# A change to a kernel

A Trainium2 kernel in raw Bass. Each change is traced through the code before it is run; then its result is given, and at the end why.

## The inputs

From the reference program:

~~~python
D_MODEL = 1024
BATCH = 1
SEQ = 512
DEPTH = 1
DEC_BATCH = 8
DEC_SEQ = 4
PAST_LEN = 4096
PAGE_SIZE = 128
DN_HEADS = 8
DN_HEAD_DIM = 128
DN_WIDTH = DN_HEADS * DN_HEAD_DIM
QKV_WIDTH = 3 * DN_WIDTH
CONV_WIDTH = 4
DN_CHUNK = 64
POOL_WINDOWS = (2, 4, 8, 16)
POOL_GROUPS = len(POOL_WINDOWS)
POOL_GROUP_DIM = 128
POOL_WIDTH = POOL_GROUPS * POOL_GROUP_DIM
POOL_OUT_GROUP = D_MODEL // POOL_GROUPS
POOL_BUF = max(POOL_WINDOWS) - 1
IN_WIDTH = QKV_WIDTH + 2 * DN_HEADS + DN_WIDTH + POOL_WIDTH + 2 * D_MODEL
PEER_HEADS = 8
PEER_NKEYS = 128
PEER_EXPERTS = PEER_NKEYS * PEER_NKEYS
PEER_TOPK = 16
PEER_KEY_HALF = 128
PEER_TOKEN_BLOCK = 512
EPS = 1e-6
kernel_name = 'hybrid_deltanet_pool_peer_adaln_step'
_drawn_inputs = setup_inputs
def setup_inputs(seed: int = 0) -> dict:
    key = jax.random.key(seed)
    ks = jax.random.split(key, 24)
    f32 = jnp.float32
    D = D_MODEL
    def nrm(k, shape, s):
        return jax.random.normal(k, shape, f32) * s
    return {
        'x_prompt': nrm(ks[0], (BATCH, SEQ, D), 1.0),
        'x_sample': nrm(ks[1], (DEC_BATCH, DEC_SEQ, D), 1.0),
        'c_prompt': nrm(ks[2], (BATCH, D), 1.0),
        'c_sample': nrm(ks[3], (DEC_BATCH, D), 1.0),
        'state_conv': nrm(ks[4], (DEPTH, DEC_BATCH, CONV_WIDTH - 1, QKV_WIDTH), 1.0),
        'state_delta': nrm(ks[5], (DEPTH, DEC_BATCH, DN_HEADS, DN_HEAD_DIM, DN_HEAD_DIM), 0.05),
        'state_pool': nrm(ks[6], (DEPTH, DEC_BATCH, POOL_BUF, POOL_WIDTH), 1.0),
        'w_ada': nrm(ks[7], (DEPTH, D, 6 * D), 0.5 * D ** -0.5),
        'b_ada': nrm(ks[8], (DEPTH, 6 * D), 0.02),
        'norm1_g': 1.0 + nrm(ks[9], (DEPTH, D), 0.02),
        'w_in': nrm(ks[10], (DEPTH, D, IN_WIDTH), D ** -0.5),
        'conv_w': nrm(ks[11], (DEPTH, CONV_WIDTH, QKV_WIDTH), CONV_WIDTH ** -0.5),
        'a_log': jnp.log(jax.random.uniform(ks[12], (DEPTH, DN_HEADS), f32, 1.0, 8.0)),
        'dt_bias': nrm(ks[13], (DEPTH, DN_HEADS), 0.1),
        'dn_norm_g': 1.0 + nrm(ks[14], (DEPTH, DN_HEAD_DIM), 0.02),
        'w_pool': nrm(ks[15], (DEPTH, POOL_GROUPS, POOL_GROUP_DIM, POOL_OUT_GROUP), POOL_GROUP_DIM ** -0.5),
        'pool_scale': 1.0 + nrm(ks[16], (DEPTH, D), 0.1),
        'w_out': nrm(ks[17], (DEPTH, D, D), D ** -0.5),
        'norm2_g': 1.0 + nrm(ks[18], (DEPTH, D), 0.02),
        'w_query': nrm(ks[19], (DEPTH, D, PEER_HEADS * 2 * PEER_KEY_HALF), D ** -0.5),
        'sub_keys': nrm(ks[20], (DEPTH, PEER_HEADS, 2, PEER_NKEYS, PEER_KEY_HALF), PEER_KEY_HALF ** -0.5),
        'expert_u': nrm(ks[21], (DEPTH, PEER_EXPERTS, D), D ** -0.5),
        'expert_v': nrm(ks[22], (DEPTH, PEER_EXPERTS, D), 0.5),
        'final_norm_g': 1.0 + nrm(ks[23], (D,), 0.02),
    }
def setup_inputs(seed=0):
    import zlib
    import numpy as np
    out = dict(_drawn_inputs(seed))
    spreads = {}
    factors = {'state_delta': 3.396,
     'dt_bias': 3.33,
     'dn_norm_g': 8.0,
     'pool_scale': 2.94,
     'norm2_g': 4.54,
     'final_norm_g': 2.91}
    for name, (base, spread) in spreads.items():
        noise = np.random.default_rng([zlib.crc32(name.encode()), seed]).standard_normal(out[name].shape)
        drawn = base * np.exp(spread * noise) if base else spread * noise
        out[name] = __import__('jax').numpy.asarray(drawn.astype(out[name].dtype))
    for name, factor in factors.items():
        out[name] = (out[name] * factor).astype(out[name].dtype)
    return out
~~~

## The kernel

This version passes the check below. Parts that the changes do not touch are left out, as marked.

~~~python
from contextlib import ExitStack
import numpy as np
import concourse.bass as bass
from concourse import mybir
F32 = mybir.dt.float32
F32R = mybir.dt.float32r
U32 = mybir.dt.uint32
ALU = mybir.AluOpType
ACT = mybir.ActivationFunctionType
AX_X = mybir.AxisListType.X
P = 128
D = 1024
KC = D // P
TP = 512
NSEQ, LS = 8, 4
TS = NSEQ * LS
NT = TP + TS
HN = NT // 2
NG = 1 + NSEQ
H = 8
CW = 4
NC = TP // P
TT = NC + 1
# ... lines 24 to 26 left out
CB = CW - 1 + TP + NSEQ * SEG_C
CY = CB - (CW - 1)
# ... lines 29 to 36 left out
N_Z, N_GA, N_POOL, N_GB = 8, 8, 4, 8
# ... lines 38 to 40 left out
C_GB = C_POOL + N_POOL
C_QKV = C_GB + N_GB
# ... lines 43 to 52 left out
NLV = 6
# ... lines 54 to 95 left out
class Chunk:
    def __init__(self, base, off=0, per=0, i=0):
        k = base + off
        self.slot = k % 2
        self.turn = (k // 2) if per == 0 else i * (per // 2) + (k // 2)
        self.n = k if per == 0 else i * per + k
        self.make = lambda d: Chunk(base, off + d, per, i)
    def __add__(self, d):
        return self.make(d)
class Steps:
    def __init__(self, eng, sem, before=0):
        self.eng, self.sem, self.before, self.n = eng, sem, before, 0
    def __call__(self, ins):
        ins.then_inc(self.sem, 1)
        self.n += 1
    def settle(self):
        self.eng.wait_ge(self.sem, self.before + self.n)
def build(nc, x_in, c_in, vec_in, cst_in, wba_in, ada_in, stream_in, v_in, conv_in, pool_in, delta_in,
          wpool_in, keys_in, y_out, conv_out, delta_p_out, delta_s_out, pool_out):
    with ExitStack() as ctx:
        def sb(name, shape, dt=F32, stack=ctx):
            return stack.enter_context(nc.sbuf_tensor(name, shape, dt))
        names = set()
        def sem(name):
            assert name not in names
            names.add(name)
            lasting = name in LASTING
            s = nc.alloc_semaphore(name)
            if not lasting:
                phase_sems.append(s)
            return s
# ... lines 127 to 137 left out
        eps = sb("eps", [P, 1])
# ... lines 139 to 142 left out
        def v_(name):
            return vec[:, VEC[name][0]:VEC[name][1]]
        def c_(name, rows=P):
            return cst[0:rows, CST[name][0]:CST[name][1]]
        ident, ones, ut, iota = c_("ident"), c_("ones"), c_("ut"), c_("iota")
        def level(n, rows=P):
# ... lines 149 to 151 left out
        GRAW, BETA, GCUM, ETAIL, ETOT, NBEG = range(6)
# ... lines 153 to 166 left out
        with ExitStack() as st:
            zg = sb("zg", [P, KC, NT], stack=st)
            mixed = sb("mixed", [P, KC, NT], stack=st)
# ... lines 170 to 181 left out
            with ExitStack() as st2:
                cbuf = [sb(f"cbuf{s}", [P, CB], stack=st2) for s in range(2)]
                qkv_h = [sb(f"qkv_h{s}", [P, 3, CB], stack=st2) for s in range(2)]
                qk_sq = sb("qk_sq", [P, 2, CY], stack=st2)
                qk_rs = sb("qk_rs", [P, 2, CY], stack=st2)
                hs = sb("hs", [P, 6, TT], stack=st2)
                decay = sb("decay", [P, TP], stack=st2)
# ... lines 189 to 193 left out
                qk = sb("qk", [P, TP], stack=st2)
                tu = sb("tu", [P, TP], stack=st2)
                ti = sb("ti", [P, TP], stack=st2)
                ap_ = [sb(f"ap_{n}", [P, TP], stack=st2) for n in range(NLV)]
                k_tail = sb("k_tail", [P, TP], stack=st2)
                v_beta = sb("v_beta", [P, TP], stack=st2)
# ... lines 200 to 208 stand in the diff
                kb_s = sb("kb_s", [P, H, TS], stack=st2)
                qe_s = sb("qe_s", [P, H, TS], stack=st2)
# ... lines 211 to 264 left out
        pp = [ctx.enter_context(nc.psum_tensor(f"pp{s}", [P, 2, 512], F32)) for s in range(2)]
        dd = ctx.enter_context(nc.psum_tensor("dd", [P, 4, 512], F32))
# ... lines 267 to 276 left out
        def gate_act(act, s, value):
            act.wait_ge(s, value)
            act.sem_inc(act_gate, 1)
        def gate_dve(dve, s, value):
            dve.wait_ge(s, value)
            dve.sem_inc(dve_gate, 1)
        def gate_pool(pool, s, value):
            pool.wait_ge(s, value)
            pool.sem_inc(pool_gate, 1)
        def load_chunk(sp, k):
# ... lines 287 to 290 left out
            sp.dma_start(w_raw[k.slot][:], src).then_inc(w_landed[k.slot], 16)
        def split_hi(act, k):
            act.wait_ge(w_landed[k.slot], 16 * k.turn + 16)
            act.wait_ge(pp_done[k.slot], k.turn + 1)
            nc.scalar.activation(w_hi[k.slot][:], w_raw[k.slot][:], ACT.Copy).then_inc(w_hi_done, 1)
        def split_lo(dve, k):
            dve.wait_ge(w_hi_done, k.n + 1)
            nc.vector.tensor_tensor(w_lo[k.slot][:], w_raw[k.slot][:], w_hi[k.slot][:].bitcast(F32),
                                    ALU.subtract).then_inc(w_lo_done, 1)
        def product(pe, k, part=range(KC)):
            s = k.slot
            if part[0] == 0:
                pe.wait_ge(w_lo_done, k.n + 1)
                pe.wait_ge(pp_read[s], k.turn + 1)
# ... lines 305 to 313 left out
        def done(eng, k):
            eng.wait_ge(pp_done[k.slot], k.turn + 2)
        def read(eng, k):
            eng.wait_ge(pp_read[k.slot], k.turn + 2)
# ... lines 318 to 352 left out
        with nc.Block() as block:
# ... lines 354 to 367 left out
            def _(pe):
# ... lines 369 to 387 left out
                def turn(n):
                    pe.wait_ge(ada_out, n + 1)
                    first = n < N_ADA1
                    if n == N_ADA1:
                        pe.wait_ge(rt1_done, 1)
                    for m in range(4):
                        at = (4 * (n if first else n - N_ADA1) + m) * NG
                        last = nc.tensor.transpose((pp[1] if first else pp[0])[:, 0 if first else 1, at:at + NG],
                                                   ada_t[0:NG, n % 4, m * P:(m + 1) * P],
                                                   cst[0:NG, CST["ident"][0]:CST["ident"][0] + NG])
                    last.then_inc(ada_turned, 1)
# ... lines 399 to 429 left out
            def _(act):
                a_ = Steps(act, p0_act)
# ... lines 432 to 438 left out
                nc.scalar.activation(halves(rstd1[:]), pp[0][:, :, 0:HN], ACT.Sqrt, bias=eps[:],
                                     scale=1.0 / D).then_inc(rt1_done, 1)
# ... lines 441 to 469 left out
            def _(dve):
# ... lines 471 to 475 left out
                def conditioning(lo, hi, src, aff, sc, g):
                    bias = v_("b_ada")[:, lo:hi].unsqueeze(2).to_broadcast([P, hi - lo, NG])
# ... lines 478 to 523 left out
        with nc.Block() as block:
# ... lines 525 to 553 left out
            def _(act):
                def each(base, n, into, func):
                    with act.Fori(0, n // 2) as i:
                        for o in range(2):
# ... lines 558 to 563 left out
                            nc.scalar.activation(out, pp[k.slot][:, :, 0:HN], func).then_inc(pp_read[k.slot], 1)
# ... lines 565 to 568 left out
                for g in range(N_POOL):
# ... lines 570 to 575 left out
                    nc.scalar.activation(seg, pp[k.slot][:, 1, TP - HN:HN].rearrange("p (s t) -> p s t", s=NSEQ),
                                         ACT.Copy).then_inc(pp_read[k.slot], 1)
                each(C_GB, N_GB, lambda i, o, k: (col(mixed, i, o), None), ACT.Sigmoid)
            @block.vector
            def _(dve):
                st = Steps(dve, p1_dve)
                dve.sem_inc(zg_done, 2)
# ... lines 583 to 590 left out
                with dve.Fori(0, N_GA // 2) as i:
                    for o in range(2):
# ... lines 593 to 596 left out
                        nc.vector.tensor_tensor(z, z, sig[k.slot][:], ALU.mult).then_inc(zg_done, 1)
# ... lines 598 to 639 left out
        out_st = sem("out_st")
        n_out = [0]
# ... lines 642 to 649 stand in the diff
        kk_done, ktr_done, vtr_done, kt_ready, vb_ready, qkm_ready = (
            sem("kk_done"), sem("ktr_done"), sem("vtr_done"), sem("kt_ready"), sem("vb_ready"), sem("qkm_ready"))
        lm_ready, tu_ready, tr_done, ti_ready, a_done, ap_ready, dti_done, dtu_done, ap_zero = (
            sem("lm_ready"), sem("tu_ready"), sem("tr_done"), sem("ti_ready"), sem("a_done"), sem("ap_ready"),
            sem("dti_done"), sem("dtu_done"), sem("ap_zero"))
# ... lines 655 to 662 stand in the diff
            return a.unsqueeze(2).to_broadcast([P, NC, P])
        def b_tile(a):
            return a.unsqueeze(1).to_broadcast([P, NC, P])
        def part(t, n, half):
# ... lines 667 to 682 stand in the diff
        with nc.Block() as block:
            @block.gpsimd
# ... lines 685 to 689 left out
            def _(sp):
# ... lines 691 to 693 left out
                sp.wait_ge(head_done, H)
                sp.dma_start(delta_p_out, s_fin[:]).then_inc(out_st, 16)
                sp.dma_start(conv_out, conv_new[:]).then_inc(out_st, 16)
                sp.dma_start(pool_out, pool_new[:]).then_inc(out_st, 16)
# ... lines 698 to 725 stand in the diff
                    last.then_inc(grow_done, 1)
                    for c in range(NC):
                        last = nc.tensor.matmul(dd[:, 1, c * P:(c + 1) * P], hs[:, BETA, c:c + 1].to_broadcast([P, P]),
# ... lines 729 to 734 stand in the diff
                    beside("beta")
                    pe.wait_ge(kb_ready, hv + 1)
                    for c in range(NC):
# ... lines 738 to 748 stand in the diff
                        t = slice(c * P, (c + 1) * P)
                        last = nc.tensor.transpose(dd[:, 0, t], qkv[:, 1, t], ident)
                    last.then_inc(ktr_done, 1)
                    beside("inverse")
                    pe.wait_ge(tu_ready, (NLV + 1) * hv + 1)
                    for c in range(NC):
                        t = slice(c * P, (c + 1) * P)
                        last = nc.tensor.transpose(dd[:, 2, t], tu[:, t], ident)
                    last.then_inc(tr_done, 1)
                    for n in range(NLV):
# ... lines 759 to 766 stand in the diff
                            last = nc.tensor.matmul(packed(dd[:, 1, o], n), lm[n % 2][:, t], part(ti[:, t], n, 0),
                                                    start=True, stop=True)
                        last.then_inc(a_done, 1)
                        beside(f"level {n}")
                        pe.wait_ge(tu_ready, (NLV + 1) * hv + n + 1)
                        pe.wait_ge(ap_ready, NLV * hv + n + 1)
# ... lines 773 to 779 left out
                        for c in range(NC):
                            t = slice(c * P, (c + 1) * P)
                            o = slice(c * P // 2, (c + 1) * P // 2)
# ... lines 783 to 790 stand in the diff
                            pe.wait_ge(s_ready, NC * hv + c)
                            nc.tensor.matmul(dd[:, 0, t], qkv[:, 1, t], s_run[:, (c - 1) % 2, :], start=True,
# ... lines 793 to 797 left out
                        nc.tensor.matmul(dd[:, 1, t], tu[:, t], (r_new if c else v_beta)[:, t], start=True,
                                         stop=True).then_inc(vn_done, 1)
                        beside(f"scan {c}")
# ... lines 801 to 810 stand in the diff
                    done(act, k)
                    act.wait_ge(conv_done, col + 1)
                    b = cbuf[k.slot]
                    nc.scalar.activation(b[:, CW - 1:CW - 1 + HN], pp[k.slot][:, 0, 0:HN], ACT.Copy)
                    nc.scalar.activation(b[:, CW - 1 + HN:CS0], pp[k.slot][:, 1, 0:TP - HN], ACT.Copy)
                    seg = b[:, CS0:CB].rearrange("p (s t) -> p s t", s=NSEQ)[:, :, CW - 1:SEG_C]
                    nc.scalar.activation(seg, pp[k.slot][:, 1, TP - HN:HN].rearrange("p (s t) -> p s t", s=NSEQ),
# ... lines 818 to 874 stand in the diff
                    for n in range(NLV):
                        act.wait_ge(a_done, NLV * hv + n + 1)
                        nc.scalar.activation(part(ap_[n][:], n, 0), packed(dd[:, 1, 0:TP // 2], n),
                                             ACT.Copy).then_inc(ap_ready, 1)
                        beside(f"level {n}")
                    for c in range(NC):
                        t = slice(c * P, (c + 1) * P)
                        act.wait_ge(vn_done, NC * hv + c + 1)
# ... lines 883 to 904 stand in the diff
                dve.sem_inc(conv_done, 2)
                def conv(st, k, a, par, r, taps):
                    col = 3 * a + r
                    b = cbuf[k.slot]
                    def w(tap):
                        return vec[:, bass.ds(col * CW + (VEC["conv_w"][0] + tap), 1)]
                    y = qkv_h[par][:, r, 0:CY]
                    for tap in taps:
                        if tap == 0:
                            segs = b[:, CS0:CB].rearrange("p (s t) -> p s t", s=NSEQ)
                            old = conv_st[:, bass.ds(col, 1), :, :].rearrange("p a s t -> p (a s) t")
                            new = conv_new[:, bass.ds(col, 1), :, :].rearrange("p a s t -> p (a s) t")
                            gate_dve(dve, pp_read[k.slot], k.turn + 2)
                            st(nc.vector.tensor_copy(segs[:, :, 0:CW - 1], old))
                            st(nc.vector.tensor_copy(new[:, 0:1, :], b[:, CS0 - CW + 1:CS0].unsqueeze(1)))
                            st(nc.vector.tensor_copy(new[:, 1:NG, :], segs[:, :, LS:SEG_C]))
                            st.settle()
                            st(nc.vector.tensor_scalar(y, b[:, 0:CY], w(0), None, ALU.mult))
                            continue
                        st.settle()
                        ins = nc.vector.scalar_tensor_tensor(out=y, in0=b[:, tap:tap + CY], scalar=w(tap), in1=y,
                                                             op0=ALU.mult, op1=ALU.add)
                        if tap < CW - 1:
# ... lines 928 to 964 stand in the diff
                        last = nc.vector.tensor_scalar(decay[:, t], dd[:, 0, t], hs[:, GCUM, c:c + 1], 0.0,
                                                       ALU.subtract, ALU.min)
                    last.then_inc(dmin_done, 1)
# ... lines 968 to 976 stand in the diff
                    st(nc.vector.tensor_tensor(tiles(tu[:]), tiles(lt[:]), b_tile(level(0)), ALU.mult))
# ... lines 978 to 987 stand in the diff
                            nc.vector.tensor_tensor(tiles(lm[(n + 1) % 2][:]), tiles(lt[:]), b_tile(level(n + 2)),
                                                    ALU.mult).then_inc(lm_ready, 1)
                            dve.wait_ge(ti_ready, NLV * hv + n + 1)
                            dve.wait_ge(dti_done, (NLV - 1) * hv + n + 1)
                            nc.vector.tensor_tensor(part(ti[:], n, 0), part(ti[:], n, 0), packed(dd[:, 2, 0:TP // 2], n),
                                                    ALU.subtract).then_inc(ti_ready, 1)
                        dve.wait_ge(tu_ready, (NLV + 1) * hv + n + 1)
                        dve.wait_ge(dtu_done, NLV * hv + n + 1)
                        nc.vector.tensor_tensor(part(tu[:], n, 1), part(tu[:], n, 1), packed(dd[:, 3, 0:TP // 2], n),
                                                ALU.subtract).then_inc(tu_ready, 1)
                        if n == 0:
                            dve.wait_ge(ktr_done, hv + 1)
                            nc.vector.tensor_tensor(tiles(k_tail[:]), tiles(dd[:, 0, :]), b_cols(hs[:, ETAIL, 0:NC]),
                                                    ALU.mult).then_inc(kt_ready, 1)
# ... lines 1002 to 1007 stand in the diff
                        t = slice(c * P, (c + 1) * P)
                        if c:
                            dve.wait_ge(ks_done, (NC - 1) * hv + c)
                            dve.wait_ge(vb_ready, hv + 1)
                            nc.vector.scalar_tensor_tensor(out=r_new[:, t], in0=dd[:, 0, t], scalar=hs[:, NBEG, c:c + 1],
                                                           in1=v_beta[:, t], op0=ALU.mult, op1=ALU.add).then_inc(r_ready, 1)
# ... lines 1014 to 1017 left out
                        if c == 0:
                            nc.vector.tensor_copy(dst, dd[:, 2, t]).then_inc(s_ready, 1)
                        else:
                            if c == NC - 1:
                                dst = s_fin[:, bass.ds(hv, 1), :].rearrange("p a n -> p (a n)")
                            gate_dve(dve, s_ready, NC * hv + c)
                            nc.vector.scalar_tensor_tensor(out=dst, in0=s_run[:, (c - 1) % 2, :],
# ... lines 1025 to 1041 stand in the diff
            "lm", "a", "ap", "du", "kt", "vb", "ks", "ksc", "kst", "r", "vn", "vnc", "o", "osq", "oss", "ors", "km",
            "ds", "snew", "dve", "act", "mix", "kst_read")}
# ... lines 1044 to 1050 left out
        with nc.Block() as block:
# ... lines 1052 to 1068 left out
            def _(pe):
# ... lines 1070 to 1081 left out
                last.then_inc(s3["qk"], 1)
# ... lines 1083 to 1137 left out
                for h in range(H):
# ... lines 1139 to 1144 left out
                    last.then_inc(s3["ds"], 1)
            @block.scalar
            def _(act):
                a_ = Steps(act, s3["act"])
                act.wait_ge(s3["dsub"], 1)
                nc.scalar.activation(eg_s[:], dd[:, 0, 0:H * TS].rearrange("p (h t) -> p h t", h=H),
                                     ACT.Exp).then_inc(s3["egrow"], 1)
                act.wait_ge(s3["dsub"], 2)
                nc.scalar.activation(decay_s[:], decay_s[:], ACT.Exp).then_inc(s3["dexp"], 1)
# ... lines 1154 to 1169 left out
                a_(nc.scalar.activation(ors_s[:], dd[:, 1, 0:H * TS].rearrange("p (h t) -> p h t", h=H), ACT.Sqrt,
                                        bias=eps[:], scale=1.0 / P))
# ... lines 1172 to 1203 left out
                nc.vector.tensor_tensor(tu_s[:], head_tile(cst[0:TS, CST["ident"][0]:CST["ident"][0] + TS]), tu_s[:],
                                        ALU.subtract).then_inc(s3["tu"], 1)
# ... lines 1206 to 1230 left out
                st(nc.vector.scalar_tensor_tensor(out=ors_s[:], in0=ors_s[:], scalar=v_("dn_g"), in1=zg[:, :, TP:NT],
                                                  op0=ALU.mult, op1=ALU.mult))
# ... lines 1233 to 1263 left out
        with nc.Block() as block:
# ... lines 1265 to 1285 left out
            def _(act):
# ... lines 1287 to 1294 left out
                nc.scalar.activation(halves(rstd2[:]), dd[:, 0:2, 0:HN], ACT.Sqrt, bias=eps[:],
                                     scale=1.0 / D).then_inc(rt2_done, 1)
# ... lines 1297 to 1299 left out
            def _(dve):
                split_act(dve, mixed, mix_hi_done, mix_lo_done)
                n_own = 2
# ... lines 1303 to 1392 left out
        with nc.Block() as block:
            @block.scalar
            def _(act):
# ... lines 1396 to 1398 left out
                def evac(u, n):
                    for q in range(n // 4):
                        s, b = (q // NQ) % 2, q // NQ
                        if q % NQ == 0:
                            act.wait_ge(gates_st[s], u * 32 + (16 * (b // 2) + 16))
                        act.wait_ge(quad_done, u * TQ + (q + HOTS + 1))
                        out = gstage[s][:, :, 4 * (q % NQ):4 * (q % NQ) + 4].rearrange("p j t -> p t j")
                        nc.scalar.activation(out, dd[:, q % 4, :].rearrange("p (t j) -> p t j", t=4),
                                             ACT.Copy).then_inc(quad_read, 1)
# ... lines 1408 to 1419 left out
            def _(pe):
# ... lines 1421 to 1430 left out
                def turn(t):
                    pe.wait_ge(trio_ready, t + 1)
                    pe.wait_ge(gcols_ready, t + 1)
                    for n in range(3):
                        last = nc.tensor.transpose(pp[0][:, 0, n * P:(n + 1) * P], trio[:, n, :], ident)
                    last.then_inc(trio_tr, 1)
# ... lines 1437 to 1458 left out
            def _(dve):
# ... lines 1460 to 1462 left out
                n_own = 5 * 2 * H + 1 + 5 * H + 5 + 6 + 2
# ... lines 1464 to 1551 left out
                with dve.Fori(1, TT) as t:
                    take(t - 1)
                    places = [0]
                    def beside():
                        places[0] += 1
                        if 2 < places[0] <= 2 + TQ:
                            hot(t - 1, places[0] - 3)
# ... lines 1559 to 1688 left out
        with nc.Block() as block:
# ... lines 1690 to 1712 left out
            def _(act):
# ... lines 1714 to 1717 left out
                nc.scalar.activation(halves(rstd3[:]), dd[:, 0:2, 0:HN], ACT.Sqrt, bias=eps[:],
                                     scale=1.0 / D).then_inc(rt3_done, 1)
# ... lines 1720 to 1736 left out
def layout(i):
# ... lines 1738 to 1747 left out
    qkv = rows(w_in[:, :qkv_w], 3 * H).reshape(3, H, P, D).transpose(1, 0, 2, 3).reshape(3 * H, P, D)
# ... lines 1749 to 1775 left out
def kernel(**inputs):
# ... lines 1777 to 1789 left out
    conv = r["out_conv"].reshape(P, H, 3, NG, CW - 1).transpose(3, 4, 2, 1, 0).reshape(NG, CW - 1, 3 * D)
# ... lines 1791 to 1795 left out
~~~

## The check

Each version is built for the chip and then run in the instruction-level simulator with its race detector on. The run must end, and the outputs must be finite and agree with the reference within bounds. A version can fail by a data race, a semaphore race, a deadlock, NaN or inf, wrong values, a read of memory that it has not written, or a refusal by the build. The simulator fills memory that was never written with NaN and refuses most reads of bytes that still belong to an earlier tile.

## Change 1, to the kernel above

~~~diff
--- before.py
+++ after.py
@@ -200,9 +200,9 @@
                 v_new = sb("v_new", [P, TP], stack=st2)
                 r_new = sb("r_new", [P, TP], stack=st2)
                 s_run = sb("s_run", [P, 2, P], stack=st2)
+                o_sb = sb("o_sb", [P, TP], stack=st2)
                 o_sq = sb("o_sq", [P, TP], stack=st2)
                 o_rs = sb("o_rs", [P, TP], stack=st2)
-                o_t = sb("o_t", [P, TP], stack=st2)
             with ExitStack() as st2:
                 s_s = sb("s_s", [P, H, NSEQ, P], stack=st2)
                 eg_s = sb("eg_s", [P, H, TS], stack=st2)
@@ -642,8 +642,9 @@
         s_ld = sem("s_ld")
         conv_done = sem("conv_done")
         head_done = sem("head_done")
-        silu_done, sq_done, ss_done, rs_done, qk_ready = (
-            sem("silu_done"), sem("sq_done"), sem("ss_done"), sem("rs_done"), sem("qk_ready"))
+        silu_qk_done, silu_v_done, sq_done, ss_done, ss_read, rs_done, qk_ready = (
+            sem("silu_qk_done"), sem("silu_v_done"), sem("sq_done"), sem("ss_done"), sem("ss_read"), sem("rs_done"),
+            sem("qk_ready"))
         hs_ready, grow_done, brow_done, egrow_done, dmin_done, dexp_done, kb_ready, qe_ready = (
             sem("hs_ready"), sem("grow_done"), sem("brow_done"), sem("egrow_done"), sem("dmin_done"),
             sem("dexp_done"), sem("kb_ready"), sem("qe_ready"))
@@ -655,8 +656,9 @@
         ks_done, r_ready, vn_done, vn_ready, o_done, ds_done, s_ready = (
             sem("ks_done"), sem("r_ready"), sem("vn_done"), sem("vn_ready"), sem("o_done"), sem("ds_done"),
             sem("s_ready"))
-        osq_done, oss_done, ors_done, o_read = sem("osq_done"), sem("oss_done"), sem("ors_done"), sem("o_read")
-        p2_dve, p2_act = sem("p2_dve"), sem("p2_act")
+        o_copied, osq_done, oss_done, ors_log, ors_done = (
+            sem("o_copied"), sem("osq_done"), sem("oss_done"), sem("ors_log"), sem("ors_done"))
+        p2_dve, p2_out = sem("p2_dve"), sem("p2_out")
         def tiles(t):
             return t.rearrange("p (c n) -> p c n", c=NC)
         def b_cols(a):
@@ -667,16 +669,22 @@
             return t.rearrange("p (b two s) -> p b two s", two=2, s=2 << n)[:, :, half, :]
         def packed(t, n):
             return t.rearrange("p (b s) -> p b s", s=2 << n)
-        def heads_in_turn(eng, first, turn):
+        def heads_in_turn(eng, first, turn, finish):
             def chunks(i, head):
                 return [Chunk(C_QKV, 3 * head + r, 6, i) for r in range(3)]
-            first([Chunk(C_QKV, r) for r in range(3)])
+            zero, one_ = chunks(0, 0), chunks(0, 1)
+            first(zero)
+            turn(0, 0, zero[2], one_)
             with eng.Fori(0, H // 2 - 1) as i:
-                turn(2 * i, 0, chunks(i, 1))
-                turn(2 * i + 1, 1, chunks(i, 2))
-            turn(H - 2, 0, chunks(H // 2 - 1, 1))
-            turn(H - 1, 1, None)
-        PIECES = {"norm": 6, "beta": 4, "inverse": 6, **{f"level {n}": 1 for n in range(NLV)}, "scan 0": 2}
+                own, nxt, after = chunks(i, 1), chunks(i, 2), chunks(i, 3)
+                turn(2 * i + 1, 1, own[2], nxt)
+                turn(2 * i + 2, 0, nxt[2], after)
+            turn(H - 1, 1, chunks(H // 2 - 1, 1)[2], None)
+            finish(H - 1)
+        def has_prior(hv):
+            return not (isinstance(hv, int) and hv == 0)
+        PIECES = {"beta": 4, "inverse": 4, **{f"level {n}": 1 for n in range(NLV)}, "scan 0": 2,
+                  "state 0": 1, "scan 1": 1, "state 1": 1, "scan 2": 1, "state 2": 1, "scan 3": 1, "sums 0": 1, "sums 1": 1}
         assert sum(PIECES.values()) == 3 * KC
         ended, now = now, list(phase_sems)
         phase_sems.clear()
@@ -698,28 +706,36 @@
                 n_out[0] += 3
             @block.tensor
             def _(pe):
+                def norm_sums(a, r, k):
+                    pe.wait_ge(sq_done, 2 * a + (r + 1))
+                    read(pe, k)
+                    if r:
+                        pe.wait_ge(ss_read, 2 * a + 1)
+                    for b in range(2):
+                        last = nc.tensor.matmul(pp[k.slot][:, b, 0:CY // 2], ones,
+                                                qk_sq[:, r, b * (CY // 2):(b + 1) * (CY // 2)],
+                                                start=True, stop=True)
+                    last.then_inc(ss_done, 1)
+                def output_sums(hv):
+                    pe.wait_ge(osq_done, hv + 1)
+                    nc.tensor.matmul(dd[:, 1, :], ones, o_sq[:], start=True, stop=True).then_inc(oss_done, 1)
                 def first(chunks):
                     for k in chunks:
                         product(pe, k)
-                def head(hv, par, chunks):
+                    for r in range(2):
+                        norm_sums(0, r, chunks[1])
+                def head(hv, par, own_v, chunks):
                     qkv = qkv_h[par]
                     count = [0]
                     def beside(place):
                         if chunks is not None:
                             for _ in range(PIECES.get(place, 0)):
                                 at = count[0]
+                                if at == 0:
+                                    pe.wait_ge(ss_read, 2 * hv + 2)
                                 product(pe, chunks[at // KC], range(at % KC, at % KC + 1))
                                 count[0] += 1
-                    pe.wait_ge(sq_done, hv + 1)
-                    for r in range(2):
-                        for b in range(2):
-                            last = nc.tensor.matmul(dd[:, 2 * r + b, 0:CY // 2], ones,
-                                                    qk_sq[:, r, b * (CY // 2):(b + 1) * (CY // 2)],
-                                                    start=True, stop=True)
-                    last.then_inc(ss_done, 1)
-                    beside("norm")
                     pe.wait_ge(hs_ready, hv + 1)
-                    pe.wait_ge(rs_done, hv + 1)
                     for c in range(NC):
                         last = nc.tensor.matmul(dd[:, 0, c * P:(c + 1) * P], hs[:, GRAW, c:c + 1].to_broadcast([P, P]),
                                                 ut, start=True, stop=True)
@@ -729,6 +745,8 @@
                                                 ident, start=True, stop=True)
                     last.then_inc(brow_done, 1)
                     pe.wait_ge(qk_ready, 2 * hv + 2)
+                    if has_prior(hv):
+                        pe.wait_ge(o_copied, hv)
                     for c in range(NC):
                         t = slice(c * P, (c + 1) * P)
                         nc.tensor.matmul(dd[:, 3, t], qkv[:, 1, t], qkv[:, 0, t], start=True, stop=True)
@@ -738,11 +756,8 @@
                         t = slice(c * P, (c + 1) * P)
                         last = nc.tensor.matmul(dd[:, 2, t], qkv[:, 1, t], kb[:, t], start=True, stop=True)
                     last.then_inc(kk_done, 1)
-                    pe.wait_ge(silu_done, 3 * hv + 3)
-                    for c in range(NC):
-                        t = slice(c * P, (c + 1) * P)
-                        last = nc.tensor.transpose(dd[:, 1, t], qkv[:, 2, t], ident)
-                    last.then_inc(vtr_done, 1)
+                    if has_prior(hv):
+                        output_sums(hv - 1)
                     pe.wait_ge(dmin_done, hv + 1)
                     pe.wait_ge(egrow_done, hv + 1)
                     for c in range(NC):
@@ -759,8 +774,9 @@
                         pe.wait_ge(lm_ready, NLV * hv + n + 1)
                         pe.wait_ge(ti_ready, NLV * hv + n + 1)
                         if n == 0:
-                            pe.wait_ge(vb_ready, hv + 1)
                             pe.wait_ge(qkm_ready, hv + 1)
+                            if has_prior(hv):
+                                pe.wait_ge(ors_log, hv)
                         for c in range(NC):
                             t = slice(c * P, (c + 1) * P)
                             o = slice(c * P // 2, (c + 1) * P // 2)
@@ -783,8 +799,15 @@
                             last = nc.tensor.matmul(packed(dd[:, 3, o], n), ap_[n][:, t], part(tu[:, t], n, 1),
                                                     start=True, stop=True)
                         last.then_inc(dtu_done, 1)
+                        if n == 2:
+                            pe.wait_ge(silu_v_done, hv + 1)
+                            pe.wait_ge(kt_ready, hv + 1)
+                            for c in range(NC):
+                                t = slice(c * P, (c + 1) * P)
+                                last = nc.tensor.transpose(dd[:, 0, t], qkv[:, 2, t], ident)
+                            last.then_inc(vtr_done, 1)
                     pe.wait_ge(tu_ready, (NLV + 1) * hv + NLV + 1)
-                    pe.wait_ge(kt_ready, hv + 1)
+                    pe.wait_ge(vb_ready, hv + 1)
                     for c in range(NC):
                         t = slice(c * P, (c + 1) * P)
                         if c:
@@ -801,10 +824,14 @@
                         pe.wait_ge(vn_ready, NC * hv + c + 1)
                         nc.tensor.matmul(dd[:, 2, t], k_tail[:, t], v_new[:, t], start=True, stop=True).then_inc(ds_done, 1)
                         nc.tensor.matmul(dd[:, 3, t], v_new[:, t], qk[:, t], start=(c == 0), stop=True).then_inc(o_done, 1)
-                    pe.wait_ge(osq_done, hv + 1)
-                    nc.tensor.matmul(dd[:, 0, :], ones, o_sq[:], start=True, stop=True).then_inc(oss_done, 1)
-                    pe.wait_ge(o_read, hv + 1)
-                heads_in_turn(pe, first, head)
+                        beside(f"state {c}")
+                    if chunks is not None:
+                        for r in range(2):
+                            norm_sums(hv + 1, r, chunks[1])
+                            beside(f"sums {r}")
+                def finish(hv):
+                    output_sums(hv)
+                heads_in_turn(pe, first, head, finish)
             @block.scalar
             def _(act):
                 def evac(k, col):
@@ -818,57 +845,70 @@
                                          ACT.Copy).then_inc(pp_read[k.slot], 1)
                 def silu(a, par, r):
                     act.wait_ge(conv_done, 3 * a + (r + 3))
-                    nc.scalar.activation(qkv_h[par][:, r, 0:CY], qkv_h[par][:, r, 0:CY], ACT.Silu).then_inc(silu_done, 1)
-                def squares(a, par):
-                    act.wait_ge(silu_done, 3 * a + 2)
-                    nc.scalar.activation(qk_sq[:], qkv_h[par][:, 0:2, 0:CY], ACT.Square).then_inc(sq_done, 1)
+                    nc.scalar.activation(qkv_h[par][:, r, 0:CY], qkv_h[par][:, r, 0:CY], ACT.Silu).then_inc(
+                        silu_v_done if r == 2 else silu_qk_done, 1)
+                def square(a, par, r):
+                    act.wait_ge(silu_qk_done, 2 * a + (r + 1))
+                    nc.scalar.activation(qk_sq[:, r], qkv_h[par][:, r, 0:CY], ACT.Square).then_inc(sq_done, 1)
                 def log_exp():
                     act.add_instruction(mybir.InstLoadActFuncSet(
                         name=nc.get_next_instruction_name(), act_func_set_id=LOG_EXP_SET,
                         engine=mybir.EngineType.Activation))
+                def norms(a, slot):
+                    for r in range(2):
+                        rs = qk_rs[:, r].rearrange("p (b n) -> p b n", b=2)
+                        act.wait_ge(ss_done, 2 * a + (r + 1))
+                        nc.scalar.activation(rs, pp[slot][:, :, 0:CY // 2], ACT.Ln, bias=eps[:]).then_inc(ss_read, 1)
+                        act.wait_ge(ss_read, 2 * a + (r + 1))
+                        nc.scalar.activation(rs, rs, ACT.Exp, scale=-0.5).then_inc(rs_done, 1)
+                def output_square(hv):
+                    act.wait_ge(o_copied, hv + 1)
+                    nc.scalar.activation(o_sq[:], o_sb[:], ACT.Square).then_inc(osq_done, 1)
+                def output_norm(hv):
+                    act.wait_ge(oss_done, hv + 1)
+                    nc.scalar.activation(o_rs[:], dd[:, 1, :], ACT.Ln, bias=eps[:], scale=1.0 / P).then_inc(ors_log, 1)
+                    act.wait_ge(ors_log, hv + 1)
+                    nc.scalar.activation(o_rs[:], o_rs[:], ACT.Exp, scale=-0.5).then_inc(ors_done, 1)
                 def first(chunks):
-                    for r, k in enumerate(chunks):
-                        split_hi(act, k + 1)
-                        evac(k, r)
-                        if r:
-                            silu(0, 0, r - 1)
-                    silu(0, 0, 2)
-                    squares(0, 0)
+                    for r in range(2):
+                        split_hi(act, chunks[r] + 1)
+                        evac(chunks[r], r)
+                    split_hi(act, chunks[2] + 1)
+                    for r in range(2):
+                        silu(0, 0, r)
+                        square(0, 0, r)
                     log_exp()
-                def head(hv, par, chunks):
+                    norms(0, chunks[1].slot)
+                def head(hv, par, own_v, chunks):
                     qkv = qkv_h[par]
                     nxt = hv + 1
-                    n_own = 3
-                    a_ = Steps(act, p2_act, n_own * hv)
                     def beside(place):
+                        if place == "start":
+                            evac(own_v, 3 * hv + 2)
+                            if has_prior(hv):
+                                output_square(hv - 1)
+                        elif place == "level 0" and has_prior(hv):
+                            output_norm(hv - 1)
+                        elif place == "level 1":
+                            silu(hv, par, 2)
                         if chunks is None:
                             return
-                        if place == "norm":
-                            split_hi(act, chunks[0] + 1)
-                        elif place == "decay":
+                        if place == "decay":
+                            split_hi(act, chunks[1])
+                        elif place == "level 2":
                             evac(chunks[0], 3 * nxt)
-                            split_hi(act, chunks[1] + 1)
-                        elif place == "level 0":
+                        elif place == "level 3":
+                            split_hi(act, chunks[2])
+                        elif place == "scan 0":
+                            silu(nxt, 1 - par, 0)
                             evac(chunks[1], 3 * nxt + 1)
+                        elif place == "scan 1":
+                            square(nxt, 1 - par, 0)
                             split_hi(act, chunks[2] + 1)
-                        elif place == "level 3":
-                            silu(nxt, 1 - par, 0)
-                        elif place == "scan 0":
-                            silu(nxt, 1 - par, 1)
-                            squares(nxt, 1 - par)
-                        elif place == "scan 1":
-                            evac(chunks[2], 3 * nxt + 2)
-                        elif place == "scan 3":
-                            silu(nxt, 1 - par, 2)
-                    act.wait_ge(ss_done, hv + 1)
-                    rs = qk_rs[:].rearrange("p r (b n) -> p (r b) n", b=2)
-                    a_(nc.scalar.activation(rs, dd[:, :, 0:CY // 2], ACT.Ln, bias=eps[:]))
-                    a_.settle()
-                    nc.scalar.activation(rs, rs, ACT.Exp, scale=-0.5).then_inc(rs_done, 1)
-                    beside("norm")
+                    beside("start")
                     act.wait_ge(dmin_done, hv + 1)
+                    nc.scalar.activation(decay[:], decay[:], ACT.Exp).then_inc(dexp_done, 1)
                     nc.scalar.activation(eg_row[:], dd[:, 0, :], ACT.Exp).then_inc(egrow_done, 1)
-                    nc.scalar.activation(decay[:], decay[:], ACT.Exp).then_inc(dexp_done, 1)
                     beside("decay")
                     act.wait_ge(tr_done, hv + 1)
                     nc.scalar.activation(ti[:], dd[:, 2, :], ACT.Copy).then_inc(ti_ready, 1)
@@ -883,22 +923,22 @@
                         nc.scalar.activation(v_new[:, t], dd[:, 1, t], ACT.Copy).then_inc(vn_ready, 1)
                         beside(f"scan {c}")
                     if chunks is not None:
-                        log_exp()
+                        silu(nxt, 1 - par, 1)
+                        square(nxt, 1 - par, 1)
+                    log_exp()
                     act.wait_ge(o_done, NC * hv + NC)
-                    nc.scalar.activation(o_sq[:], dd[:, 3, :], ACT.Square).then_inc(osq_done, 1)
-                    act.wait_ge(oss_done, hv + 1)
-                    a_(nc.scalar.activation(o_rs[:], dd[:, 0, :], ACT.Ln, bias=eps[:], scale=1.0 / P))
-                    a_.settle()
-                    a_(nc.scalar.activation(o_rs[:], o_rs[:], ACT.Exp, scale=-0.5))
-                    a_.settle()
-                    act.sem_inc(ors_done, 1)
-                    assert a_.n == n_own
+                    nc.scalar.activation(o_sb[:], dd[:, 3, :], ACT.Copy).then_inc(o_copied, 1)
+                    if chunks is not None:
+                        norms(nxt, chunks[1].slot)
+                def finish(hv):
+                    output_square(hv)
+                    output_norm(hv)
                 act.wait_ge(ap_zero, NLV)
-                heads_in_turn(act, first, head)
+                heads_in_turn(act, first, head, finish)
             @block.vector
             def _(dve):
                 n_conv = 6
-                n_head = 7
+                n_head = 6
                 for s in range(2):
                     nc.vector.memset(cbuf[s][:, 0:CW - 1], 0.0).then_inc(p2_dve, 1)
                 dve.wait_ge(p2_dve, 2)
@@ -928,37 +968,60 @@
                             st(ins)
                         else:
                             ins.then_inc(conv_done, 1)
+                def normalise(a, par):
+                    q, k = (qkv_h[par][:, r, 0:CY] for r in range(2))
+                    dve.wait_ge(rs_done, 2 * a + 1)
+                    nc.vector.scalar_tensor_tensor(out=q, in0=q, scalar=float(P) ** -0.5, in1=qk_rs[:, 0, :],
+                                                   op0=ALU.mult, op1=ALU.mult).then_inc(qk_ready, 1)
+                    dve.wait_ge(rs_done, 2 * a + 2)
+                    nc.vector.tensor_tensor(k, k, qk_rs[:, 1, :], ALU.mult).then_inc(qk_ready, 1)
+                def gated(hv, step):
+                    z = zg[:, bass.ds(hv, 1), 0:TP].rearrange("p a n -> p (a n)")
+                    m = mixed[:, bass.ds(hv, 1), 0:TP].rearrange("p a n -> p (a n)")
+                    if step == 0:
+                        dve.wait_ge(ors_done, hv + 1)
+                        nc.vector.tensor_tensor(o_sq[:], o_sb[:], o_rs[:], ALU.mult).then_inc(p2_out, 1)
+                    elif step == 1:
+                        dve.wait_ge(p2_out, 2 * hv + 1)
+                        nc.vector.scalar_tensor_tensor(out=o_sq[:], in0=o_sq[:], scalar=v_("dn_g"), in1=z,
+                                                       op0=ALU.mult, op1=ALU.mult).then_inc(p2_out, 1)
+                    else:
+                        dve.wait_ge(p2_out, 2 * hv + 2)
+                        nc.vector.tensor_tensor(m, m, o_sq[:], ALU.add).then_inc(head_done, 1)
                 def first(chunks):
                     st = Steps(dve, p2_dve, 2)
-                    for r, k in enumerate(chunks):
-                        split_lo(dve, k + 1)
-                        conv(st, k, 0, 0, r, range(CW))
-                    assert st.n == 3 * n_conv
-                def head(hv, par, chunks):
+                    for r in range(2):
+                        split_lo(dve, chunks[r] + 1)
+                        conv(st, chunks[r], 0, 0, r, range(CW))
+                    split_lo(dve, chunks[2] + 1)
+                    assert st.n == 2 * n_conv
+                    normalise(0, 0)
+                def head(hv, par, own_v, chunks):
                     qkv = qkv_h[par]
-                    st = Steps(dve, p2_dve, (3 * n_conv + n_head) * hv + (2 + 3 * n_conv))
+                    st = Steps(dve, p2_dve, (3 * n_conv + n_head) * hv + (2 + 2 * n_conv))
                     def beside(place):
+                        own = {"inverse": (0, 1), "level 0": (2, 3)}.get(place)
+                        if own:
+                            conv(st, own_v, hv, par, 2, own)
+                        if has_prior(hv):
+                            at = {"level 1": 0, "level 2": 1, "level 5": 2}.get(place)
+                            if at is not None:
+                                gated(hv - 1, at)
                         if chunks is None:
                             return
-                        if place == "norm":
-                            split_lo(dve, chunks[0] + 1)
-                        elif place == "inverse":
-                            split_lo(dve, chunks[1] + 1)
-                        elif place == "scan 0":
+                        if place == "beta":
+                            split_lo(dve, chunks[1])
+                        elif place == "level 5":
+                            split_lo(dve, chunks[2])
+                        elif place == "scan 3":
                             split_lo(dve, chunks[2] + 1)
-                        r, taps = {"level 0": (0, (0, 1)), "level 1": (0, (2, 3)), "level 2": (1, (0,)),
-                                   "level 3": (1, (1,)), "level 4": (1, (2,)), "level 5": (1, (3,)),
-                                   "scan 1": (2, (0,)), "scan 2": (2, (1, 2)), "scan 3": (2, (3,))}.get(place, (0, ()))
+                        r, taps = {"level 3": (0, (0, 1)), "level 4": (0, (2, 3)),
+                                   "scan 1": (1, (0, 1)), "scan 2": (1, (2, 3))}.get(place, (0, ()))
                         conv(st, chunks[r], hv + 1, 1 - par, r, taps)
-                    gate_dve(dve, silu_done, 3 * hv + 3)
+                    if has_prior(hv):
+                        gate_dve(dve, s_ready, NC * hv)
                     nc.vector.tensor_copy(hs[:].unsqueeze(3), tok[:, :, :, bass.ds(hv, 1)]).then_inc(hs_ready, 1)
-                    beside("norm")
                     dve.wait_ge(hs_ready, hv + 1)
-                    dve.wait_ge(rs_done, hv + 1)
-                    nc.vector.scalar_tensor_tensor(out=qkv[:, 0, 0:CY], in0=qkv[:, 0, 0:CY], scalar=float(P) ** -0.5,
-                                                   in1=qk_rs[:, 0, :], op0=ALU.mult, op1=ALU.mult).then_inc(qk_ready, 1)
-                    nc.vector.tensor_tensor(qkv[:, 1, 0:CY], qkv[:, 1, 0:CY], qk_rs[:, 1, :],
-                                            ALU.mult).then_inc(qk_ready, 1)
                     dve.wait_ge(grow_done, hv + 1)
                     for c in range(NC):
                         t = slice(c * P, (c + 1) * P)
@@ -968,9 +1031,8 @@
                     dve.wait_ge(brow_done, hv + 1)
                     dve.wait_ge(qk_ready, 2 * hv + 2)
                     nc.vector.tensor_tensor(kb[:], qkv[:, 1, 0:TP], dd[:, 1, :], ALU.mult).then_inc(kb_ready, 1)
+                    beside("beta")
                     dve.wait_ge(dexp_done, hv + 1)
-                    st(nc.vector.tensor_tensor(tiles(decay[:]), tiles(decay[:]), b_tile(ut), ALU.mult))
-                    st.settle()
                     dve.wait_ge(kk_done, hv + 1)
                     st(nc.vector.tensor_tensor(lt[:], dd[:, 2, :], decay[:], ALU.mult))
                     st.settle()
@@ -978,10 +1040,9 @@
                     st.settle()
                     nc.vector.tensor_tensor(tiles(tu[:]), b_tile(ident), tiles(tu[:]), ALU.subtract).then_inc(tu_ready, 1)
                     nc.vector.tensor_tensor(tiles(lm[0][:]), tiles(lt[:]), b_tile(level(1)), ALU.mult).then_inc(lm_ready, 1)
-                    nc.vector.tensor_tensor(qk[:], dd[:, 3, :], decay[:], ALU.mult).then_inc(qkm_ready, 1)
-                    dve.wait_ge(vtr_done, hv + 1)
-                    nc.vector.tensor_tensor(tiles(v_beta[:]), tiles(dd[:, 1, :]), b_cols(hs[:, BETA, 0:NC]),
-                                            ALU.mult).then_inc(vb_ready, 1)
+                    st(nc.vector.tensor_tensor(qk[:], dd[:, 3, :], decay[:], ALU.mult))
+                    st.settle()
+                    nc.vector.tensor_tensor(tiles(qk[:]), tiles(qk[:]), b_tile(ut), ALU.mult).then_inc(qkm_ready, 1)
                     beside("inverse")
                     for n in range(NLV):
                         if n < NLV - 1:
@@ -1002,6 +1063,10 @@
                         elif n == 1:
                             dve.wait_ge(egrow_done, hv + 1)
                             nc.vector.tensor_tensor(qe[:], qkv[:, 0, 0:TP], eg_row[:], ALU.mult).then_inc(qe_ready, 1)
+                        elif n == 3:
+                            dve.wait_ge(vtr_done, hv + 1)
+                            nc.vector.tensor_tensor(tiles(v_beta[:]), tiles(dd[:, 0, :]), b_cols(hs[:, BETA, 0:NC]),
+                                                    ALU.mult).then_inc(vb_ready, 1)
                         beside(f"level {n}")
                     seg = qkv[:, :, CS0:CB].rearrange("p r (s t) -> p r s t", s=NSEQ)[:, :, :, 0:LS]
                     for c in range(NC):
@@ -1025,17 +1090,13 @@
                                                            scalar=hs[:, ETOT, c:c + 1], in1=dd[:, 2, t],
                                                            op0=ALU.mult, op1=ALU.add).then_inc(s_ready, 1)
                         beside(f"scan {c}")
-                    dve.wait_ge(ors_done, hv + 1)
-                    nc.vector.tensor_tensor(o_t[:], dd[:, 3, :], o_rs[:], ALU.mult).then_inc(o_read, 1)
-                    dve.wait_ge(o_read, hv + 1)
-                    z = zg[:, bass.ds(hv, 1), 0:TP].rearrange("p a n -> p (a n)")
-                    m = mixed[:, bass.ds(hv, 1), 0:TP].rearrange("p a n -> p (a n)")
-                    st(nc.vector.scalar_tensor_tensor(out=o_t[:], in0=o_t[:], scalar=v_("dn_g"), in1=z,
-                                                      op0=ALU.mult, op1=ALU.mult))
-                    st.settle()
-                    nc.vector.tensor_tensor(m, m, o_t[:], ALU.add).then_inc(head_done, 1)
-                    assert chunks is None or st.n == 3 * n_conv + n_head, st.n
-                heads_in_turn(dve, first, head)
+                    if chunks is not None:
+                        normalise(hv + 1, 1 - par)
+                        assert st.n == 3 * n_conv + n_head, st.n
+                def finish(hv):
+                    for step in range(3):
+                        gated(hv, step)
+                heads_in_turn(dve, first, head, finish)
                 dve.wait_ge(head_done, H)
         s3 = {n: sem("s3_" + n) for n in (
             "grow", "brow", "egrow", "dsub", "dexp", "kb", "qe", "qk", "kk", "ktr", "vtr", "qkm", "tu", "tr", "ti",
~~~

### Trace

1. The diff, hunk by hunk.
 - Buffers: `o_t` is dropped and `o_sb` added, with the same [P, TP] shape.
 - Semaphores: `silu_done` splits into `silu_qk_done` and `silu_v_done`. `ss_read`, `o_copied`, `ors_log` and `p2_out` are new. `o_read` and `p2_act` are gone.
 - `heads_in_turn`: head 0 is peeled off, the loop runs heads 2i+1 and 2i+2, and `finish(H - 1)` is added. `PIECES` is redistributed.
 - PE: norm sums move from `dd` to `pp[k.slot]`. `output_sums(hv-1)` goes into dd bank 1 after kk. The V transpose moves to bank 0 after level 2. Level 0 gains a wait on `ors_log`.
 - ACT: norms are per r, and `output_square` and `output_norm` move into the next head. The v evacuation moves to "start", and the v SiLU to "level 1".
 - DVE: `normalise`, the three-step `gated`, the V conv at "inverse"/"level 0", and the `ut` mask moved from `decay` to `qk`.

2. Build-time counts.
 - `PIECES`: 4 + 4 + 6 + 2 + 6 (state 0, scan 1, state 1, scan 2, state 2, scan 3) + 2 = 24 = 3·KC. The assert holds.
 - DVE `n_head`: the old 7 loses the `decay` step and the `o_t` step and gains the `qk` step, giving 6.
 - One conv makes 4 + 2 = 6 `st` steps. `first` runs two convs and asserts 2·6. Each head runs its own v conv plus two for the next head, so 3·6 + 6 per head agrees with the base `2 + 2 * n_conv`.
 - Space is unchanged by the buffer swap. The count of semaphores grows by three; the total is in left-out lines.

3. Heads covered: `turn(0)`, then i = 0, 1, 2 gives 1,2 / 3,4 / 5,6, then `turn(7)`. Parities are 0, 1, 0, …, 1. `chunks(i,1)` is head 2i+1, so `own[2]` matches. `has_prior` is False only for the integer 0. In the loop hv is 2i+1 and not an int, so it is True. Head 7 is an int other than 0, so also True.

4. Norm sums in `pp`. Could chunk 3 overwrite the sums held in chunk 1's slot? Chunks 1 and 3 share a slot. Before the first piece of the next head, PE does `pe.wait_ge(ss_read, 2 * hv + 2)`, which needs both Ln reads. `norm_sums` with r = 1 waits `ss_read` 2a+1. The evacuation of chunk 1 is covered by `read(pe, k)`. Closed by these waits.

5. Chunk pipeline in head 0.
 - PE consumes chunk 0 of head 1 at "beta" and "inverse" (8 pieces), chunk 1 at levels 0–5 plus scan 0 (8), and chunk 2 from "state 0" to "sums 1" (8).
 - Chunk 1 reuses the slot of `own_v`, which ACT evacuates at "start".
 - ACT splits chunk 1 at "decay" and DVE finishes it at "beta", before level 0 needs it.
 - Chunk 0 is evacuated at "level 2", before chunk 2 needs its slot. ACT splits chunk 2 at "level 3" and DVE finishes at "level 5".
 - Chunk 1 is evacuated by ACT at "scan 0", after PE's scan 0 pieces.
 
 No cycle shows here.

6. V path. DVE finishes the v conv at "level 0", making `conv_done` 2 + 3 = 5 for head 0. ACT's `silu(hv, par, 2)` at "level 1" waits 3·0 + 5 = 5. PE transposes into bank 0 after level 2, having waited `silu_v_done` 1 and `kt_ready` 1, the latter being the last reader of bank 0. DVE reads it at n == 3, and PE waits `vb_ready` before the scan. Closed.

7. Output buffers. `o_sq` is written by `output_square`, read by PE, then rewritten by `gated` steps 0 and 1 after `ors_done`, itself after `oss_done`. The next `output_square` comes at the next "start", after ACT waited on `vn_done`, which depends on a later DVE `r_ready`. `o_sb` is rewritten only at the end of a head, after the same chain. No overlap found.

8. Bank 1 in head 1 (hv = 1).
 - Brow is written, DVE reads it into `kb`, and PE waits `kb_ready` 2.
 - After kk, PE runs `output_sums(0)`: it waits `osq_done` 1, which ACT supplied at "start", and increments `oss_done` to 1.
 - The sums must then be read by ACT before the level 0 product overwrites bank 1. PE asks for this with `if has_prior(hv): pe.wait_ge(ors_log, hv)`, that is `ors_log` ≥ 1, under `if n == 0:` and before the matmuls into `dd[:, 1, o]`.
 - Those matmuls end in `last.then_inc(a_done, 1)`.

9. Who raises `ors_log` to 1? Only `output_norm(0)`, by its Ln: `.then_inc(ors_log, 1)`. Where does ACT issue that in head 1? `elif place == "level 0" and has_prior(hv): output_norm(hv - 1)`. The caller is:
 `for n in range(NLV):` / `act.wait_ge(a_done, NLV * hv + n + 1)` / the copy into `ap_[n]` / `beside(f"level {n}")`.
 So ACT first waits for `a_done` ≥ 6·1 + 0 + 1 = 7 and only afterwards reaches "level 0".

10. Is `a_done` 7 available without PE passing its wait? Head 0 gives one increment per level, six in all: its own wait on `ors_log` is skipped because `has_prior(0)` is False. The seventh is head 1's level 0 product, which stands behind the `ors_log` wait in PE's stream.
 So PE waits for `ors_log` 1, held by ACT behind `a_done` 7, held by PE.

11. Could another place on ACT reach `output_norm(0)` earlier? "start" runs only `evac` and `output_square`. "decay" runs only `split_hi`. After the `ti` copy the level loop follows directly. `finish` calls it only for head 7, after all heads. No printed line preloads `ors_log`: the printed `sem_inc` calls touch other semaphores, and `ors_log` is new in this diff, so untouched lines cannot raise it. The cycle stands, on every schedule.

12. Remaining places, briefly. Bank 3 in head 1 is guarded by `o_copied`. Bank 2 is guarded through `hs_ready`, which follows `gate_dve(dve, s_ready, NC * hv)`. `decay` without its mask stays finite because of the min with 0, and `qk` gets `ut` afterwards. `lt` is masked by `level(n)`, whose contents are left out. The new ACT and DVE operands are accesses to PSUM and SBUF in fp32; the Trainium skill's PSUM page allows both engines to read PSUM.

13. Weighing. Head 0 shows no race or unready wait in the printed lines. Head 1 cannot pass level 0: PE needs the Ln of the previous head's output norm, and ACT places that Ln behind the very product PE withholds. The forecast is a deadlock in the first trip of the head loop, certain and ahead of any numeric comparison.

Verdict before the run: it deadlocks (chance of passing: 2 in 100).

### Result

The version deadlocked.

~~~text
DeadlockException: Deadlock detected!
simulate(): machine quiescent with 25 timeline(s) still parked — deadlock:
  Core 0: PE waits for ACT, ACT waits for PE.
  The program has branches, so an instruction said to be still to come may never run.
  Core 0: PE is stuck at I-1661 (Matmult, kernel.py:783): ors_log (Sem163) is 0 and must be >= 1. ACT I-2663 (Activation, kernel.py:869) would add 1, but comes 1 instruction after I-2661, where ACT is stuck; 3 more instructions would add t
~~~

## Trying a fix

Steps 8 to 11 already found it: PE's `ors_log` 0, must be >= 1, is head 1's level 0 wait; ACT's Ln (kernel.py:869) sits behind `a_done` 7. The message is cut after "3 more instructions". The Ln must come before the level loop; moving it keeps PE's guard of bank 1.

~~~diff
--- before.py
+++ after.py
@@ -888,5 +888,5 @@
                             if has_prior(hv):
                                 output_square(hv - 1)
-                        elif place == "level 0" and has_prior(hv):
+                        elif place == "inverse" and has_prior(hv):
                             output_norm(hv - 1)
                         elif place == "level 1":
@@ -913,4 +913,5 @@
                     act.wait_ge(tr_done, hv + 1)
                     nc.scalar.activation(ti[:], dd[:, 2, :], ACT.Copy).then_inc(ti_ready, 1)
+                    beside("inverse")
                     for n in range(NLV):
                         act.wait_ge(a_done, NLV * hv + n + 1)
~~~

PE issues `output_sums(hv - 1)` before the `tu` transposes that raise `tr_done`, so ACT, past `tr_done` and with `ti_ready` already issued, finds `oss_done` coming without any level product. The Ln then releases PE. Counts, buffers and space stay the same, and `o_rs` was last read in the previous head. What remains is a second fault hidden in later heads, in the new norm sums or values; the printed waits there look complete. Chance of passing: 85 in 100.

The patched version passed the check.

The run confirms that the cycle is gone and that the later heads and `finish` hide no second fault in the simulator; the patched version was not run on a chip. The patch cures the fault and keeps PE's bank guard. It gives up placing the norm after the level 0 copy: that copy now follows the Ln and Exp on ACT. The code shows `beside("decay")` as another place, since `oss_done` needs no level product.

## Why change 1 failed

The deciding rule comes from the code: a wait must not precede, on its own engine, the work that its setter needs. Before the change, the output norm ran inside its own head after `o_done`, and PE's level 0 guard of bank 1 was `vb_ready`, which needed no level product. The Trainium skill's page on debugging hangs lists unsatisfiable semaphore waits as a cause, so a chip would hang too (not run).

The trace in hindsight. Steps 9 and 10 decided it, and both hold. The setter that the message names plus three more fit the code: two heads in the loop body, head 7 and `finish`.

The patched version changes only where ACT issues `output_norm`, so the printed checks of steps 4 to 7 on the `pp` sums, chunk order, V path and `o_sq` are borne out in the simulator. Step 12's `level(n)` masks and step 2's semaphore total rested on left-out lines; the patched version's pass covers them.

To carry over. When a wait is added, as here where work for one head is deferred into the next and its bank needs a guard, find the setter on its engine and check that nothing ahead of it there waits, directly or through another engine, for work behind the new wait, starting at the first head where the wait is active.
